# A change to a kernel

A Trainium2 kernel in Tile. Each change is traced through the code before it is run; then its result is given, and at the end why.

## The inputs

From the reference program:

~~~python
D_MODEL = 1024
BATCH = 1
SEQ = 1024
DEPTH = 1
GRID_W = 64
CTX_LEN = 256
GLA_HEADS = 4
GLA_DK = D_MODEL // 2
GLA_DV = D_MODEL
GLA_HK = GLA_DK // GLA_HEADS
GLA_HV = GLA_DV // GLA_HEADS
GLA_RANK = 16
GLA_GATE_NORM = 16.0
GLA_CHUNK = 64
CONV_CH = D_MODEL
CONV_K = 3
N_EXPERTS = 16
EC_CAPACITY = 2
D_EXPERT = 2 * D_MODEL
N_MOD = 6
EPS = 1e-6
P_IN = 2 * GLA_DK + 2 * GLA_DV + 2 * GLA_RANK + 3 * CONV_CH + 2 * D_MODEL
kernel_name = "hybrid_gla_shortconv_ecmoe_dit"
_drawn_inputs = setup_inputs
def setup_inputs(seed: int = 0) -> dict:
    key = jax.random.key(seed)
    ks = jax.random.split(key, 21)
    D = D_MODEL
    def nrm(k, shape, s):
        return jax.random.normal(k, shape, jnp.float32) * s
    return {
        "x": nrm(ks[0], (BATCH, SEQ, D), 1.0),
        "c": nrm(ks[1], (BATCH, D), 1.0),
        "ctx": nrm(ks[2], (BATCH, CTX_LEN, D), 1.0),
        "c_ctx": nrm(ks[3], (D,), 1.0),
        "w_ada": nrm(ks[4], (DEPTH, D, N_MOD * D), 0.5 * D ** -0.5),
        "b_ada": nrm(ks[5], (DEPTH, N_MOD * D), 0.01),
        "norm1_g": 1.0 + nrm(ks[6], (DEPTH, D), 0.05),
        "norm2_g": 1.0 + nrm(ks[7], (DEPTH, D), 0.05),
        "w_in": nrm(ks[8], (DEPTH, D, P_IN), D ** -0.5),
        "gla_w_a_up": nrm(ks[9], (DEPTH, 2, GLA_RANK, GLA_DK), GLA_RANK ** -0.5),
        "gla_b_a": nrm(ks[10], (DEPTH, 2, GLA_DK), 0.1),
        "gla_norm_g": 1.0 + nrm(ks[11], (DEPTH, GLA_HV), 0.05),
        "gla_w_o": nrm(ks[12], (DEPTH, GLA_DV, D), GLA_DV ** -0.5),
        "conv_w": nrm(ks[13], (DEPTH, CONV_K, CONV_CH), CONV_K ** -0.5),
        "conv_w_out": nrm(ks[14], (DEPTH, CONV_CH, D), CONV_CH ** -0.5),
        "merge_w_out": nrm(ks[15], (DEPTH, D, D), D ** -0.5),
        "router_w": nrm(ks[16], (DEPTH, D, N_EXPERTS), D ** -0.5),
        "exp_w_gate": nrm(ks[17], (DEPTH, N_EXPERTS, D, D_EXPERT), D ** -0.5),
        "exp_w_up": nrm(ks[18], (DEPTH, N_EXPERTS, D, D_EXPERT), D ** -0.5),
        "exp_w_down": nrm(ks[19], (DEPTH, N_EXPERTS, D_EXPERT, D), D_EXPERT ** -0.5),
        "final_g": 1.0 + nrm(ks[20], (D,), 0.05),
    }
def setup_inputs(seed=0):
    import zlib
    import numpy as np
    out = dict(_drawn_inputs(seed))
    spreads = {}
    factors = {'ctx': 5.584,
     'c_ctx': 8.0,
     'b_ada': 5.036,
     'norm2_g': 4.853,
     'gla_w_a_up': 2.853,
     'gla_b_a': 8.0,
     'gla_norm_g': 8.0}
    for name, (base, spread) in spreads.items():
        noise = np.random.default_rng([zlib.crc32(name.encode()), seed]).standard_normal(out[name].shape)
        drawn = base * np.exp(spread * noise) if base else spread * noise
        out[name] = __import__('jax').numpy.asarray(drawn.astype(out[name].dtype))
    for name, factor in factors.items():
        out[name] = (out[name] * factor).astype(out[name].dtype)
    return out
~~~

## The kernel

This version passes the check below. Parts that the changes do not touch are left out, as marked.

~~~python
from contextlib import ExitStack
import concourse.bass as bass
import concourse.tile as tile
from concourse import mybir
from concourse.masks import make_identity
from concourse._compat import with_exitstack
F32 = mybir.dt.float32
F32R = mybir.dt.float32r
I32 = mybir.dt.int32
U32 = mybir.dt.uint32
U8 = mybir.dt.uint8
BF16 = mybir.dt.bfloat16
AF = mybir.ActivationFunctionType
OP = mybir.AluOpType
AX = mybir.AxisListType
D = 1024
N = 1024
NCTX = 256
KT = 8
H = 4
DK = 128
DV = 256
C = 128
# ... lines 24 to 28 left out
O_Q, O_K, O_V, O_G, O_LR, O_U, O_BG, O_CG, O_RG, O_RC = 0, 512, 1024, 2048, 3072, 3104, 4128, 5152, 6176, 7200
@with_exitstack
def block_kernel(ctx: ExitStack, tc, x, c, cx, c_ctx, w_ada, b_ada, norm1_g, norm2_g, w_in, w_a_up, b_a,
# ... lines 32 to 34 left out
    V, S, G, T = nc.vector, nc.scalar, nc.gpsimd, nc.tensor
    x, cx, out = x[0], cx[0], out[0]
    w_ada, w_in, w_a_up, gla_w_o = w_ada[0], w_in[0], w_a_up[0], gla_w_o[0]
# ... lines 38 to 44 left out
    dram = ctx.enter_context(tc.tile_pool(name="dram", bufs=1, space=bass.MemoryType.DRAM))
    psum = ctx.enter_context(tc.tile_pool(name="psum", bufs=8, space=bass.MemoryType.PSUM))
    const = ctx.enter_context(tc.tile_pool(name="const", bufs=1))
# ... lines 48 to 58 left out
    def ps(name="ps"):
        return psum.tile([128, 512], F32, name=name, tag="ps")
# ... lines 61 to 63 left out
    def mm3(p, a, b, first, last):
        T.matmul(p, a[0], b[0], start=first, stop=False)
        T.matmul(p, a[0], b[1], start=False, stop=False)
        T.matmul(p, a[1], b[0], start=False, stop=last)
    def products(p, ab, w, first, last, again=False):
        seq = [q for a, b in ab for q in ((a[0], b[0]), (a[0], b[1]) if w == 0 else (a[1], b[0]))]
        seq += [(a[1], b[0]) if w == 0 else (a[0], b[1]) for a, b in ab]
        for i, (a, b) in enumerate(seq):
            T.matmul(p, a, b, start=first and i == 0, stop=last and i == len(seq) - 1, skip_group_check=again)
# ... lines 73 to 76 left out
    def drain(gen, n=None):
        i = 0
        while n is None or i < n:
            try:
                next(gen)
            except StopIteration:
                return True
            i += 1
        return False
    class Stream:
        def __init__(self, units, load, halve, ahead_load, ahead_split):
            self.u, self.load, self.halve = units, load, halve
            self.al, self.asp = ahead_load, ahead_split
            self.limit = len(units)
            self.nl = self.ns = self.nu = 0
            self.raw, self.out = {}, {}
        def fill(self, n=None):
            while self.nl < min(self.limit, self.ns + (n or (self.al(self.ns) if callable(self.al) else self.al))):
                self.raw[self.nl] = self.load(self.u[self.nl])
                self.nl += 1
        def get(self, ahead=None):
            i = self.nu
            self.nu += 1
            want = min(self.limit, i + 1 + (self.asp if ahead is None else ahead))
            while self.ns < want:
                self.fill()
                self.out[self.ns] = self.halve(self.u[self.ns], self.raw.pop(self.ns))
# ... lines 104 to 106 left out
    WRAW, WHL = 3, 3
    def w_load(u):
        src, nk, cols, scale = u
        raw = wts.tile([128, 1024], F32, name="wraw", tag="wraw", bufs=WRAW)
        nc.sync.dma_start(raw.rearrange("p (k c) -> p k c", k=nk), src.rearrange("(k p) c -> p k c", p=128))
        return raw
    def w_halve(u, raw):
        src, nk, cols, scale = u
        if scale == "merge":
            hi, lo = X("mwh"), X("mwl")
            return raw
        hi = wts.tile([128, 1024], F32R, name="whi", tag="whi", bufs=WHL)
        lo = wts.tile([128, 1024], F32R, name="wlo", tag="wlo", bufs=WHL)
        if scale == "dve":
            V.tensor_copy(hi, raw)
            V.tensor_sub(lo, raw, hi.bitcast(F32))
        elif scale is None:
            split(hi, lo, raw)
        else:
            for k in range(nk):
                q = slice(k * cols, (k + 1) * cols)
                S.activation(hi[:, q], raw[:, q], AF.Copy, scale=scale(k))
                V.scalar_tensor_tensor(lo[:, q], raw[:, q], scale(k), hi[:, q].bitcast(F32),
                                       op0=OP.mult, op1=OP.subtract)
        return lambda k: (hi[:, k * cols:(k + 1) * cols], lo[:, k * cols:(k + 1) * cols])
    units = []
    def uz(src, scale=None):
        units.append((src, 8, 128, scale))
    def um(src):
        units.append((src[0:512], 4, 256, None))
        units.append((src[512:1024], 4, 256, None))
    for k in range(KT):
        units.append((w_in[k * 128:(k + 1) * 128, O_V:O_V + 1024], 1, 1024, None))
    for h in range(H):
        uz(w_in[:, O_K + h * DK:O_K + (h + 1) * DK])
    for h in range(H):
# ... lines 143 to 145 left out
        for j in range(4):
            b_ = O_RG if h < 2 else O_RC
            j = 4 * (h % 2) + j
            uz(w_in[:, b_ + j * 128:b_ + (j + 1) * 128])
    for j in range(2):
        uz(w_in[:, O_U + j * 128:O_U + (j + 1) * 128])
    BASE = len(units)
    for j in range(8):
        uz(conv_w_out[:, j * 128:(j + 1) * 128])
    for f in range(2):
        for j in range(8):
            uz(gla_w_o[:, j * 128:(j + 1) * 128], lambda k: vcol("gn", k % 2))
    ws = Stream(units, w_load, w_halve, WRAW, 1)
    ws.limit = BASE
    def get_m():
        a, b = ws.get(2), ws.get(2)
# ... lines 162 to 164 left out
    def rstd_of(dst, ssq, n, cols, eng=None):
# ... lines 166 to 169 left out
        eng.tensor_scalar(a, ssq, 1.0 / n, EPS, op0=OP.mult, op1=OP.add)
# ... lines 171 to 173 left out
        eng.tensor_scalar(t, t, -0.5, 1.5, op0=OP.mult, op1=OP.add)
# ... lines 175 to 177 left out
    ones = const.tile([128, 128], F32, name="ones")
    V.memset(ones, 1.0)
# ... lines 180 to 189 left out
    for nm, ap in (("c", c.rearrange("a (r q) -> (a r) q", q=128)), ("cctx", c_ctx.rearrange("(r q) -> r q", q=128)),
                   ("b_ada", b_ada[:, :2 * D].rearrange("a (r q) -> (a r) q", q=128)),
                   ("g1", norm1_g.rearrange("a (r q) -> (a r) q", q=128)),
                   ("g2", norm2_g.rearrange("a (r q) -> (a r) q", q=128)),
                   ("conv", conv_w.rearrange("a w (r q) -> (a w r) q", q=128)),
# ... lines 195 to 201 left out
    T.transpose(vps[:, :128], vrow, ident)
    vec = const.tile([128, 128], F32, name="vec")
    V.tensor_copy(vec, vps[:, :128])
    def vcol(nm, i=0, n=1):
        return vec[:, VO[nm] + i:VO[nm] + i + n]
    cS = const.tile([128, 2, KT], F32, name="cS")
    sg_ = small.tile([128, 2 * KT], F32, name="sg_")
    S.activation(sg_, vec[:, 0:16], AF.Exp, scale=-1.0)
    V.tensor_scalar(sg_, sg_, 1.0, None, op0=OP.add)
    V.reciprocal(sg_, sg_)
    V.tensor_mul(cS.rearrange("p a b -> p (a b)"), sg_, vec[:, 0:16])
    gp, gpool = open_pool("gp", "right")
    gpool.tile([128, 56], F32, name="pad")
    hp, gw = open_pool("gw", "right")
    hpool = gw
    GB = 15
# ... lines 218 to 224 stand in the diff
        return xt
    def load_rows(src, t0, n):
# ... lines 227 to 233 stand in the diff
            rstd_of(rs, ssq, D, 1)
            V.tensor_scalar(xt, xt, rs, None, op0=OP.mult)
    def transposed(xs, k, p, o):
        for t, xt in enumerate(xs):
            T.transpose(p[:, o + t * 128:o + (t + 1) * 128], xt[:, k * 128:(k + 1) * 128], ident)
    def modulated(p, k, cond, hi, lo):
        w = hi.shape[1]
        y = g2("yt")
        g, b = G1[:, k, cond:cond + 1], mod[:, k, cond:cond + 1]
        if k % 2:
            V.tensor_scalar(y[:, :w], p, g, b, op0=OP.mult, op1=OP.add)
# ... lines 245 to 250 stand in the diff
        j = len(pairs)
        t = X("adaw", F32)
        t3 = t.rearrange("p (k c) -> p k c", k=8)
        for b in range(2):
            nc.sync.dma_start(t3[:, :, b * 128:(b + 1) * 128],
                              w_ada[:, b * D + j * 128:b * D + (j + 1) * 128].rearrange("(k p) c -> p k c", p=128))
        pairs.append(t3)
    load_pair()
    lrraw = hpool.tile([128, KT, 32], F32, name="lrraw")
    nc.sync.dma_start(lrraw, w_in[:, O_LR:O_LR + 32].rearrange("(k p) c -> p k c", p=128))
    ws.fill(1)
    load_pair()
    ws.fill(2)
# ... lines 264 to 268 left out
    smask = gpool.tile([128, N + 1], BF16, name="smask")
    G.memset(smask, 1.0)
    G.memset(smask[:, 0:N + 1:C], 0.0)
# ... lines 272 to 274 left out
    mod = const.tile([128, 16, 2], F32, name="mod")
    G1 = const.tile([128, KT, 2], F32, name="G1")
    cS32 = hpool.tile([128, KT, 32], F32, name="cS32")
    G.memset(cS32, 0.0)
    V.tensor_copy(cS32[:, :, 0:2], cS.rearrange("p a k -> p k a"))
    def ada_mm(j):
        p = ps()
# ... lines 282 to 288 stand in the diff
        p = ps()
        for b in range(2):
            T.transpose(p[:, b * 128:(b + 1) * 128], a[:, b * 128:(b + 1) * 128], ident)
        t = small.tile([128, 2, 2], F32, name="adat", tag="adat")
        V.tensor_reduce(t, p[:, :256].rearrange("p (b q c) -> p b c q", b=2, q=4)[:, :, 0:2, :], axis=AX.X, op=OP.add)
        V.tensor_tensor(mod[:, j:16:8, :], t, vec[:, VO["b_ada"] + j:VO["b_ada"] + 16:8, None].to_broadcast([128, 2, 2]),
                        op=OP.add)
        V.tensor_scalar(G1[:, j, :], mod[:, 8 + j, :], 1.0, vcol("g1", j), op0=OP.add, op1=OP.mult)
    def split_lr():
        for t, eng in ((lrh, 0), (lrl, 1)):
            t4 = t.rearrange("p (k a c) -> p k a c", k=8, a=4)
            if eng == 0:
                for k in range(KT):
                    S.copy(t4[:, k], lrraw[:, k, None, :].to_broadcast([128, 4, 32]))
            else:
                h4 = lrh.rearrange("p (k a c) -> p k a c", k=8, a=4)
                for k in range(KT):
                    V.tensor_tensor(t4[:, k], lrraw[:, k, None, :].to_broadcast([128, 4, 32]), h4[:, k].bitcast(F32),
                                    op=OP.subtract)
    hcX = [(q4("hch", F32R), q4("hcl", F32R)) for g in range(2)]
    hcT = [tuple(a[:, (k % 4) * 256:(k % 4 + 1) * 256] for a in hcX[k // 4]) for k in range(KT)]
    def ctx_in(k):
        p = ps()
        transposed(xc, k, p, 0)
        modulated(p[:, :NCTX], k, 1, *hcT[k])
# ... lines 314 to 328 left out
    for j in range(KT):
        if j + 2 < KT:
# ... lines 331 to 333 left out
        if j in (5, 6):
            xl2.append(load_into(war if j == 5 else wah.bitcast(F32), x, j - 1))
        if j >= 4:
            norm_rows(xl[j - 4:j - 3])
        if j + 1 < KT:
            a = ada_mm(j + 1)
        w = ws.get()
        for t in range(2):
            st = (hcT[j][0][:, t * 128:(t + 1) * 128], hcT[j][1][:, t * 128:(t + 1) * 128])
            for hf in range(2):
                wh, wl = w(0)
                mm3(pv[t][hf], st, (wh[:, hf * 512:(hf + 1) * 512], wl[:, hf * 512:(hf + 1) * 512]), j == 0, j == KT - 1)
            if t == 0 and j + 1 < KT:
                ada_cols(j + 1, a)
        mm3(plr[:, :NCTX], (lrh[:, j * 128:(j + 1) * 128], lrl[:, j * 128:(j + 1) * 128]), hcT[j], j == 0, j == KT - 1)
        if j + 1 < KT:
            ctx_in(j + 1)
    def lr_out(p, w, dst):
        S.copy(dst[0:32], p[0:32, :w])
        S.copy(dst[64:96], p[64:96, :w])
        th = g2("lr_t", F32R)
        S.copy(th[32:64, :w], p[32:64, :w])
        V.tensor_sub(dst[32:64], p[32:64, :w], th[32:64, :w].bitcast(F32))
    def low_rank(src, w, dst):
        p = ps()
        for k in range(KT):
            mm3(p[:, :w], (lrh[:, k * 128:(k + 1) * 128], lrl[:, k * 128:(k + 1) * 128]), src(k), k == 0, k == KT - 1)
        lr_out(p, w, dst)
    def decay_mm(lr, d, h, p):
        T.matmul(p, wa[:, d, h * 128:(h + 1) * 128], lr, start=True, stop=True)
    def decay_in(a, m, p, d, h):
        bcol = vcol("b_a", 4 * d + h)
        S.activation(a, p, AF.Abs, bias=bcol)
        V.tensor_scalar(m, p, bcol, 0.0, op0=OP.add, op1=OP.min)
    def after(e):
        o1 = small.tile([128, 1], F32, name="o1", tag="o1")
        V.tensor_scalar(o1, e[:, 0:1], 0.0, 1.0, op0=OP.mult, op1=OP.add)
        return o1
    def scan(out, m, mk, d):
        if d == 0:
            V.tensor_tensor_scan(out, mk, m, 0.0, op0=OP.mult, op1=OP.add)
        else:
            V.tensor_tensor_scan(out[:, ::-1], mk[:, ::-1], m[:, ::-1], 0.0, op0=OP.mult, op1=OP.add)
    lrc = hpool.tile([96, NCTX], F32R, name="lrc")
    SCX = gpool.tile([128, 2, H, DV], F32, name="SCX")
    one_n = ones[:, 0:1].to_broadcast([128, NCTX])
    ea = xl[2:4]
    ema = SCX.rearrange("p d h e -> p d (h e)")
    def ctx_decay():
# ... lines 383 to 393 left out
        for d in range(2):
            S.activation(ea[d], ea[d], AF.Exp, scale=-1.0)
# ... lines 396 to 404 left out
        for d in range(2):
# ... lines 406 to 408 left out
            for h in range(H):
                q = slice(h * 256, (h + 1) * 256)
                S.activation(ea[d][:, q], ea[d][:, q], AF.Exp, scale=-1.0 / 16, bias=bl[:, h:h + 1])
# ... lines 412 to 421 left out
    for t in range(2):
        xl2.append(load_into(xc[t], x, 6 + t))
    hT = [None] * 8
    hX = [(X(f"hTh{q}"), X(f"hTl{q}")) for q in range(4)]
    def hs(k, a, b):
        o = (k % 2) * 1024
        return hX[k // 2][0][:, o + a:o + b], hX[k // 2][1][:, o + a:o + b]
    def latent_half(xs, f):
# ... lines 430 to 436 stand in the diff
    for h in range(H):
        wk = ws.get()
        if h % 2 == 0:
            pks.append(ps())
        pk = pks[h // 2][:, (h % 2) * 256:(h % 2 + 1) * 256]
        for k in range(KT):
            mm3(pk, wk(k), hcT[k], k == 0, k == KT - 1)
        drain(lh, 2)
        norm_rows(xl2[h:h + 1])
    vcx.append(value_out(1, xl[1]))
    def ctx_states():
        for h in range(H):
            pt = ps()
            for d in range(2):
                for t in range(2):
                    T.transpose(pt[:, (2 * d + t) * 128:(2 * d + t + 1) * 128],
                                ea[d][:, h * 256 + t * 128:h * 256 + (t + 1) * 128], ident)
            kd = g2("kdc")
# ... lines 455 to 457 left out
            for d in range(2):
                for t in range(2):
                    T.matmul(pu[:, d * 256:(d + 1) * 256], kd[:, (2 * d + t) * 128:(2 * d + t + 1) * 128], vcx[t][:, h * DV:(h + 1) * DV],
# ... lines 461 to 463 left out
    lrx = gpool.tile([96, N], F32R, name="lrx")
# ... lines 465 to 467 left out
    low_rank(lambda k: hs(k, 0, 512), 512, lrx[:, 0:512])
    drain(cd, 1)
    drain(lh, 2)
    def tokens(p, w, t2):
        for b in range(2):
            t = 2 * t2 + b
            for g in range(2):
                mmw(p[:, b * 256:(b + 1) * 256], [(hs(k, t * 128, (t + 1) * 128), w(k)) for k in range(4 * g, 4 * g + 4)],
                    1, g == 0, g == 1)
    def value_block(wv, vt, t2):
        p = ps()
        tokens(p, wv, t2)
        S.copy(vt[t2 // 2][:, (t2 % 2) * 512:(t2 % 2 + 1) * 512], p)
# ... lines 481 to 487 left out
    low_rank(lambda k: hs(k, 512, 1024), 512, lrx[:, 512:1024])
    drain(cd)
    og_d = dram.tile([8, 128, N], F32, name="og_d")
    sig_d = dram.tile([2, 8, 128, N], F32, name="sig_d")
    MID, LAST = (C // 2 - 1, C // 2), (C - 1, 0)
    def head_decay(h, E, RC, S0):
        am, pp = [], []
        for d in range(2):
# ... lines 496 to 500 left out
            am.append((a, m))
        for d in range(2):
            S.activation(am[d][0], am[d][0], AF.Exp, scale=-1.0)
        o1 = after(am[1][0])
        yield
        for d in range(2):
# ... lines 507 to 509 left out
            scan(a, m, smask[:, d:N + d], d)
            b3 = a.rearrange("p (c s) -> p c s", s=C)
            mid, last = b3[:, :, MID[d]], b3[:, :, LAST[d]]
# ... lines 513 to 521 left out
            V.tensor_tensor(m3, b3, mid[:, :, None].to_broadcast([128, NCH, C]), op=OP.subtract)
            RC.append(r)
            yield
        for d in range(2):
            a, m = am[d]
            r = RC[d]
            S.activation(r, r, AF.Exp, scale=1.0 / 16)
            S.activation(a, m, AF.Exp, scale=1.0 / 16)
            S.activation(m, m, AF.Exp, scale=-1.0 / 16)
            E.append((a, m))
        yield
    def head_start(h, RC, S0):
        for d in range(2):
            r = RC[d]
            s0 = gw.tile([128, DV], F32, name="s0", tag="sf" if d == 0 else "s0b", bufs=4 if d == 0 else 1)
            V.tensor_scalar(s0, SCX[:, d, h, :], r[:, NCH:], None, op0=OP.mult)
            S0.append(s0)
    def head_core(h, E, RC, S0, vtile, o, ssq):
        qin, kin = [E[0][0], E[1][0]], [E[0][1], E[1][1]]
        def decay_keys(d):
            kd = g4("kd")
            c0 = 0 if d == 0 else 1
            kd3, ki3 = kd.rearrange("p (c s) -> p c s", s=C), kin[d].rearrange("p (c s) -> p c s", s=C)
            V.tensor_tensor(kd3[:, c0:c0 + NCH - 1], ki3[:, c0:c0 + NCH - 1],
                            RC[d][:, c0:c0 + NCH - 1, None].to_broadcast([128, NCH - 1, C]), op=OP.mult)
            return kd
        def to_tokens(kd, kt, lo_, hi_):
            p = ps()
            for c_ in range(lo_, hi_):
                T.transpose(p[:, (c_ % 4) * 128:(c_ % 4 + 1) * 128], kd[:, c_ * 128:(c_ + 1) * 128], ident)
            S.copy(kt[:, lo_ * 128:hi_ * 128], p[:, (lo_ % 4) * 128:(lo_ % 4 + hi_ - lo_) * 128])
        def outer(kt, c_, p):
            T.matmul(p, kt[:, c_ * 128:(c_ + 1) * 128], vtile(c_), start=True, stop=True)
        def update(d, c_, p, s_in, s_out):
            V.scalar_tensor_tensor(s_out, s_in, RC[d][:, c_:c_ + 1], p, op0=OP.mult, op1=OP.add)
# ... lines 557 to 564 left out
        SB = [sb_[c_ // 4][:, (c_ % 4) * 256:(c_ % 4 + 1) * 256] for c_ in range(NCH - 1)] + [S0[1]]
        for g in ((7, 6), (5, 4), (3, 2), (1,)):
            p = ps()
            for i, c_ in enumerate(g):
                outer(ktb, c_, p[:, i * 256:(i + 1) * 256])
            for i, c_ in enumerate(g):
                update(1, c_, p[:, i * 256:(i + 1) * 256], SB[c_], SB[c_ - 1])
# ... lines 572 to 578 left out
        def scores(j2):
            pa = ps()
            for d in range(2):
                for j in range(2):
                    c_ = 2 * j2 + j
                    T.matmul(pa[:, (2 * d + j) * 128:(2 * d + j + 1) * 128], kin[d][:, c_ * 128:(c_ + 1) * 128],
                             qin[d][:, c_ * 128:(c_ + 1) * 128], start=True, stop=True)
            for d in range(2):
                V.copy_predicated(AFZ[d], maskf if d == 0 else maskb, pa[:, d * 256:(d + 1) * 256])
            A = gw.tile([128, 256], F32, name="A", tag="A", bufs=2)
            V.tensor_add(A, AFZ[0], AFZ[1])
            return A
        def forward(j2):
            p = ps()
            cs = [c_ for c_ in (2 * j2, 2 * j2 + 1) if c_ < NCH - 1]
            for i, c_ in enumerate(cs):
                outer(ktf, c_, p[:, i * 256:(i + 1) * 256])
            for i, c_ in enumerate(cs):
                sn = gw.tile([128, DV], F32, name="sf", tag="sf", bufs=4)
                update(0, c_, p[:, i * 256:(i + 1) * 256], SF[c_], sn)
                SF.append(sn)
        A = scores(0)
        yield
        forward(0)
        for j2 in range(4):
# ... lines 604 to 606 left out
            for j in range(2):
                c_ = 2 * j2 + j
                pp = p[:, j * 256:(j + 1) * 256]
                T.matmul(pp, A[:, j * 128:(j + 1) * 128], vtile(c_), start=True, stop=False)
                T.matmul(pp, qin[0][:, c_ * 128:(c_ + 1) * 128], SF[c_], start=False, stop=False)
                T.matmul(pp, qin[1][:, c_ * 128:(c_ + 1) * 128], SB[c_], start=False, stop=True)
            oo = o[j2 // 2][:, (j2 % 2) * 512:(j2 % 2 + 1) * 512]
            S.copy(oo, p)
            for j in range(2):
                sq = gw.tile([128, DV], BF16, name="sqo", tag="sqo", bufs=1)
                S.activation(sq, oo[:, j * 256:(j + 1) * 256], AF.Square, accum_out=ssq[:, 2 * j2 + j:2 * j2 + j + 1])
            if j2 < 3:
                forward(j2 + 1)
            A = An
        yield
    def gate_block(which, j, f, w):
        p = ps()
        for i, _ in enumerate(products(p, [(w(k), hs(k, f * 512, (f + 1) * 512)) for k in range(KT)], 0, True, True)):
            if i == 11:
                yield
        sgm = g2("sgm")
        S.activation(sgm, p, AF.Sigmoid)
        nc.gpsimd.dma_start(sig_d[which, j, :, f * 512:(f + 1) * 512], sgm)
        yield
    def gates(h):
        for j in range(4):
            w = ws.get()
            for f in range(2):
                yield from gate_block(0 if h < 2 else 1, 4 * (h % 2) + j, f, w)
    def og_store(h, o, f):
        for j in range(2):
            p = ps()
            for t in range(4):
                T.transpose(p[:, t * 128:(t + 1) * 128], o[f][:, t * 256 + j * 128:t * 256 + (j + 1) * 128], ident)
# ... lines 641 to 646 stand in the diff
        hd = head_decay(h, E, RC, S0)
        if h:
            drain(hd, 1)
            wv = get_m()
            vt = [g4("v0"), None]
        for t2 in range(0 if h else 2, 4):
            if t2 == 2:
                vt[1] = g4("v1")
            value_block(wv, vt, t2)
            drain(hd, 1)
            if t2 == 0 and late:
                late.pop()()
        drain(hd)
        vtile = lambda t: vt[t // 4][:, (t % 4) * 256:(t % 4 + 1) * 256]
        for b in range(2):
            wqk = ws.get()
            for f in range(2):
                p = ps()
                for i, _ in enumerate(products(p, [(wqk(k), hs(k, f * 512, (f + 1) * 512)) for k in range(KT)], 0, True, True)):
                    if h == 0 and b == 1 and i % 6 == 5:
                        drain(cs_, 1)
                for d in range(2):
                    e = E[d][b][:, f * 512:(f + 1) * 512]
# ... lines 670 to 673 left out
        if h == 0:
            drain(cs_)
        head_start(h, RC, S0)
        o = [g4("o0"), g4("o1")]
        ssq = small.tile([128, NCH], F32, name="ssq_o", tag="ssq_o")
        core = head_core(h, E, RC, S0, vtile, o, ssq)
        gt = gates(h)
# ... lines 681 to 686 stand in the diff
        def scale_store(f, h=h, o=o, rs=rs):
            for t in range(4 * f, 4 * f + 4):
                os_ = o[f][:, (t % 4) * 256:(t % 4 + 1) * 256]
                V.tensor_scalar(os_, os_, rs[:, t:t + 1], None, op0=OP.mult)
            og_store(h, o, f)
        late.append(lambda f_=scale_store: (f_(0), f_(1)))
    pu0 = {}
    for i in range(2):
        w = ws.get()
        for f in range(2):
            pu0[i, f] = p = ps()
            mmw(p, [(w(k), hs(k, f * 512, (f + 1) * 512)) for k in range(KT)])
        if late:
            late.pop()()
    close(hp)
    close(gp)
    yp, ypool = open_pool("yp", "right")
    cp, cpool = open_pool("cp", "right")
# ... lines 705 to 762 stand in the diff
    def whole(*raw):
        hi = wts.tile([128, 1024], F32R, name="whi", tag="whi", bufs=WHL)
        lo = wts.tile([128, 1024], F32R, name="wlo", tag="wlo", bufs=WHL)
        w_ = 1024 // len(raw)
        for i, r in enumerate(raw):
            split(hi[:, i * w_:(i + 1) * w_], lo[:, i * w_:(i + 1) * w_], r)
        return part(hi, lo), part(hi, lo, 512)
    raws = {}
    def pair_load(n):
        if n < len(PAIRS) and n not in raws:
            b_, jp = PAIRS[n]
            raws[n] = [w_load((w_in[:, b_ + j * 128:b_ + (j + 1) * 128], 8, 128, None)) for j in (2 * jp, 2 * jp + 1)]
    def weights_side(n, A):
        if n >= len(PAIRS):
            return
        a, b = raws[n]
        A[1, 1], A[1, 2] = whole(a)
        yield
        s_ = cpool.tile([128, 1024], F32, name="s12", tag="s12", bufs=1)
        V.tensor_tensor(s_[:, :512], b[:, :512], b[:, 512:], op=OP.add)
        V.tensor_sub(s_[:, 512:], s_[:, :512], a[:, :512])
        A["s1"], A["s2"] = whole(s_)
        yield
        V.tensor_sub(b[:, :512], a[:, :512], b[:, :512])
        V.tensor_sub(a[:, 512:], a[:, 512:], s_[:, 512:])
        A["s3"], A["s4"] = whole(b[:, :512], a[:, 512:])
        yield
        w3 = cpool.tile([128, 2, 512], F32R, name="w3", tag="w3", bufs=1)
        split(w3[:, 0], w3[:, 1], b[:, 512:])
        A[2, 2] = part(w3[:, 0], w3[:, 1])
        pair_load(n + 1)
        yield
    def tk(n):
        if n in TT:
            hi, lo = TT[n]
# ... lines 798 to 847 stand in the diff
                s_ = t2_("u")
                S.copy(s_, p)
            else:
                V.tensor_tensor(s_, p, s_, op=OP.add)
            us[i, f] = s_
        return finish
    def times(p, s_, o):
        if s_ is not None:
            V.tensor_tensor(s_, p, s_, op=OP.add)
            p = s_
        V.tensor_tensor(o, p, o, op=OP.mult)
    def fin_cg(jp):
        def finish(i, f, p, s_):
# ... lines 861 to 867 stand in the diff
            us[i, f] = cvt
        return finish
    def fin_bg(jp):
        def finish(i, f, p, s_):
            times(p, s_, us[i, f])
            nc.gpsimd.dma_start(cv_d[2 * jp + i, :, f * 512:(f + 1) * 512], us[i, f])
        return finish
    def fin_g(jp):
        ot = {}
        for i, f in ((0, 0), (1, 1), (0, 1), (1, 0)):
            ot[i, f] = t2_("ot")
            nc.gpsimd.dma_start(ot[i, f], og_d[2 * jp + i, :, f * 512:(f + 1) * 512])
        def finish(i, f, p, s_):
# ... lines 881 to 889 stand in the diff
    cvT = [[None, None], [None, None]]
    def cv_load():
        for f in range(2):
            for g in range(2):
                hi, lo = cvT[g][f] = (Y("cvh"), Y("cvl"))
                for k in range(4):
                    t = t2_("cvt")
                    nc.gpsimd.dma_start(t, cv_d[4 * g + k, :, f * 512:(f + 1) * 512])
                    split(hi[:, k * 512:(k + 1) * 512], lo[:, k * 512:(k + 1) * 512], t)
                    yield
    def cv(k, f):
# ... lines 901 to 916 stand in the diff
    ogX = [[None, None], [None, None]]
    def og_load():
        for f in range(2):
            for g in range(2):
                hi, lo = X("ogh"), X("ogl")
                ogX[g][f] = (hi, lo)
                for k in range(4):
                    t = t2_("ogl")
# ... lines 925 to 930 left out
    for j in range(8):
        w = ws.get()
        for f in range(2):
            sgm = t2_("sgl")
            nc.gpsimd.dma_start(sgm, sig_d[1, j, :, f * 512:(f + 1) * 512])
            p = ps()
            mmw(p, [(w(k), cv(k, f)) for k in range(KT)])
            V.tensor_tensor(sgm, p, sgm, op=OP.mult)
# ... lines 939 to 945 stand in the diff
        f, o_ = t // 4, (k % 4) * 512 + (t % 4) * 128
        return mgX[k // 4][f][0][:, o_:o_ + 128], mgX[k // 4][f][1][:, o_:o_ + 128]
    MW = {}
    def merge_weights(nb):
        for kk in range(2):
            hi, lo = X("mwh"), X("mwl")
            MW[nb, kk] = (hi, lo)
            for q in range(2):
                raw = wts.tile([128, 2, 512], F32, name="wraw", tag="wraw", bufs=WRAW)
                r_ = kk * 512 + q * 256
                nc.sync.dma_start(raw, merge_w_out[r_:r_ + 256, nb * 512:(nb + 1) * 512].rearrange("(k p) c -> p k c", p=128))
                V.tensor_tensor(raw, raw, gt1[:, None, nb * 512:(nb + 1) * 512].to_broadcast([128, 2, 512]), op=OP.mult)
                split(hi[:, q * 1024:(q + 1) * 1024], lo[:, q * 1024:(q + 1) * 1024], raw.rearrange("p a b -> p (a b)"))
                yield
    for f in range(2):
        if f == 1:
            nc.gpsimd.dma_start(gt1, mod_d[0:1, :].to_broadcast([128, D]))
            mw0 = merge_weights(0)
        for j in range(8):
            w = ws.get()
            sgm, pt = t2_("sgl"), t2_("pt")
# ... lines 967 to 969 left out
            mmw(p, [(w(k), og(k, f)) for k in range(KT)])
# ... lines 971 to 984 left out
    DOWN = ((0, 0), (0, 1), (0, 2), (1, 0), (1, 1), (1, 2), (0, 3), (1, 3))
    for e in range(NE):
        for nb in range(4):
            for src in (w_gate, w_up):
                for kk in range(2):
                    eunits.append(src[e, kk * 512:(kk + 1) * 512, nb * 512:(nb + 1) * 512])
        for n2, kk in DOWN:
            eunits.append(w_down[e, kk * 512:(kk + 1) * 512, n2 * 512:(n2 + 1) * 512])
# ... lines 993 to 1005 left out
    def e_load(src, raw=None, gate=None):
        if raw is None:
            raw = ring()
        if gate is not None:
            gate[0].tensor_copy(raw[:, 0:1], gate[1])
        nc.sync.dma_start(raw.rearrange("p (k c) -> p k c", k=4), src.rearrange("(k p) c -> p k c", p=128))
        return raw
    def e_halve(u, raw):
        hi, lo = (xpool.tile([128, 2048], F32R, name=n, tag="X", bufs=6) for n in ("ewh", "ewl"))
        if es.ns < 3:
            S.activation(hi, raw, AF.Copy, scale=one_t)
            first.append((hi, lo, raw))
        elif es.ns < 5 or es.ns >= len(eunits) - 2:
            for q in range(4):
                q = slice(q * 512, (q + 1) * 512)
                split(hi[:, q], lo[:, q], raw[:, q])
        else:
            split(hi, lo, raw)
        return lambda k: (hi[:, k * 512:(k + 1) * 512], lo[:, k * 512:(k + 1) * 512])
    es = Stream(eunits, e_load, e_halve, lambda ns: RING + sum(ns <= i for i in SIDE), 2)
    es.limit = len(eunits) - 8
# ... lines 1027 to 1030 left out
    def e_first(*idx, gate=None):
        for i in idx:
            es.raw[i] = e_load(eunits[i], side() if i in SIDE else None, gate)
# ... lines 1034 to 1056 left out
    x1_d = dram.tile([N, D], F32, name="x1_d")
    h2_d = dram.tile([N, D], F32, name="h2_d")
    mrow = mpool.tile([32, 128], F32, name="mrow", tag="x1T", bufs=1)
    nc.gpsimd.dma_start(mrow[0:24], mod_d[1:4, :].rearrange("a (r q) -> (a r) q", q=128))
    nc.gpsimd.dma_start(mrow[24:32], final_g.rearrange("(r q) -> r q", q=128))
    wr = mpool.tile([128, KT, NE], F32, name="wr")
    nc.gpsimd.dma_start(wr, router_w.rearrange("(k p) e -> p k e", p=128))
    xh = [None] * 8
    def x_load(*ts):
        a = ts[0] * 128
        if len(ts) == 2:
            t2 = side().rearrange("p (a c) -> p a c", a=2)
            nc.sync.dma_start(t2, x[a:a + 256, :].rearrange("(a p) c -> p a c", p=128))
            xh[ts[0]], xh[ts[1]] = t2[:, 0], t2[:, 1]
        else:
            xh[ts[0]] = mpool.tile([128, D], F32, name="x1", tag="x1", bufs=1)
            nc.sync.dma_start(xh[ts[0]], x[a:a + 128, :])
    x_load(0, 1)
    x_load(2, 3)
    wr2 = mpool.tile([128, KT, 32], F32, name="wr2")
# ... lines 1077 to 1084 left out
    g2c = rp.tile([128, KT], F32, name="g2c")
    def router_weights():
        p = ps()
        T.transpose(p[:, :32], mrow, ident[:32, :32])
        V.tensor_copy(mc, p[:, :32])
        V.scalar_tensor_tensor(g2c, mc[:, 8:16], 1.0, vcol("g2", 0, 8), op0=OP.add, op1=OP.mult)
        V.tensor_tensor(wr2[:, :, :NE], wr, g2c[:, :, None].to_broadcast([128, KT, NE]), op=OP.mult)
        shb = mpool.tile([128, KT, 128], F32, name="shb", tag="h2", bufs=2)
        V.tensor_copy(shb, mc[:, 0:8, None].to_broadcast([128, KT, 128]))
# ... lines 1094 to 1096 left out
        for k in range(KT):
            T.matmul(p[:, :NE], shb[:, k], wr[:, k], start=(k == 0), stop=(k == KT - 1))
# ... lines 1099 to 1101 left out
    def finish_tile(t, xt):
        nc.gpsimd.dma_start(x1_d[t * 128:(t + 1) * 128, :], xt)
        sq = mpool.tile([128, D], BF16, name="sq2", tag="sq2", bufs=1)
        ssq = small.tile([128, 1], F32, name="ssq2", tag="ssq2")
        S.activation(sq, xt, AF.Square, accum_out=ssq)
        rs = small.tile([128, 1], F32, name="rs2", tag="rs2", bufs=4)
        rstd_of(rs, ssq, D, 1, G)
        yield
        yield
        xT = mpool.tile([128, D], F32, name="x1T", tag="x1T", bufs=1)
        for g in range(2):
            pt = ps()
            for k in range(4):
                kk = 4 * g + k
# ... lines 1116 to 1119 left out
        S.activation(h2, xt, AF.Copy, scale=rs)
# ... lines 1121 to 1133 left out
        V.scalar_tensor_tensor(lg, lg, rs, br, op0=OP.mult, op1=OP.add)
        mx = small.tile([128, 1], F32, name="mx", tag="mx")
        V.tensor_reduce(mx, lg, axis=AX.X, op=OP.max, negate=True)
        sm = small.tile([128, 1], F32, name="sm", tag="sm")
        S.activation(lg, lg, AF.Exp, bias=mx, accum_out=sm)
# ... lines 1139 to 1142 left out
        V.tensor_scalar(af, lg, sm, None, op0=OP.mult)
# ... lines 1144 to 1199 left out
    def step(n=3):
        for g in pend[:]:
            if drain(g, 1):
                pend.remove(g)
        for _ in range(n):
            drain(sg_, 1)
            drain(sa_, 1)
# ... lines 1207 to 1215 left out
        V.tensor_tensor(xx, p, xx, op=OP.add)
# ... lines 1217 to 1243 left out
    V.tensor_reduce(tcol, tmin, axis=AX.X, op=OP.min)
# ... lines 1245 to 1253 left out
    V.tensor_tensor_scan(cum.rearrange(flat), seg, sel.rearrange(flat), 0.0, op0=OP.mult, op1=OP.add)
# ... lines 1255 to 1315 left out
    V.tensor_scalar(one_g, tok[0][3], 0.0, 1.0, op0=OP.mult, op1=OP.add)
    def first_low(i):
        hi, lo, raw = first[i]
        for q in range(4):
            s_ = slice(q * 512, (q + 1) * 512)
# ... lines 1321 to 1344 left out
    def put(gen, *places):
        for where, b in places:
            where[b].append(lambda: drain(gen, 1))
    def hidden(e, nb, st):
        sg = ep.tile([128, 512], F32, name="sge", tag="sge", bufs=2)
# ... lines 1350 to 1359 left out
        hi, lo = (st["hd"][:, i, nb % 2] for i in range(2))
# ... lines 1361 to 1386 left out
        es.limit = len(eunits)
# ... lines 1388 to 1390 left out
    def row_sum(t):
        sq = ep.tile([128, D], BF16, name="sq3", tag="oh", bufs=1)
        S.activation(sq, xs[t], AF.Square, accum_out=ssq[:, t:t + 1])
# ... lines 1394 to 1398 left out
    def last_rows(n2, st):
# ... lines 1400 to 1402 left out
        sq = ep.tile([128, 512], F32, name="sq4", tag="sge", bufs=2)
# ... lines 1404 to 1413 left out
    with tc.manual_schedule(engines={mybir.EngineType.PE, mybir.EngineType.Activation, mybir.EngineType.DVE}):
        for g in range(NE * NB):
            e, b = divmod(g, NB)
            if b == 0:
# ... lines 1418 to 1421 left out
                if e + 1 < NE:
                    put(gather(e + 1), (post, g + 4), (pre, g + 6), (post, g + 7))
                    pre[g + 17].append(lambda e=e: lt.update(ei=expert_in(e + 1)))
                    for w_, b_ in ((pre, 17), (post, 17), (pre, 20), (post, 20)):
                        w_[g + b_].append(lambda: drain(lt["ei"], 1))
# ... lines 1427 to 1438 left out
            else:
                n2, kk = DOWN[b - 16]
# ... lines 1441 to 1463 left out
def kernel(**inputs):
# ... lines 1465 to 1469 left out
    for name in _INS:
        a = _np.ascontiguousarray(inputs[name])
        arrays[f"in_{name}_dram"] = a
        args.append(nc.dram_tensor(f"in_{name}_dram", a.shape, mybir.dt.from_np(a.dtype), kind="ExternalInput").ap())
# ... lines 1474 to 1478 left out
~~~

## The check

Each version is built for the chip and then run in the instruction-level simulator with its race detector on. The run must end, and the outputs must be finite and agree with the reference within bounds. A version can fail by a data race, a semaphore race, a deadlock, NaN or inf, wrong values, a read of memory that it has not written, or a refusal by the build. The simulator fills memory that was never written with NaN and refuses most reads of bytes that still belong to an earlier tile. Tile gives a tile its slot at its first write; tiles of one tag take their slots in the order in which the code first writes them, while other ready work may be reordered; a deadlock over slots is found when the kernel is built.

## Change 1, to the kernel above

~~~diff
--- before.py
+++ after.py
@@ -218,7 +218,7 @@
     def g4(name, dt=F32):
         return gw.tile([128, N], dt, name=name, tag="g4", bufs=GB)
     def g2(name, dt=F32):
-        return gw.tile([128, 512], dt, name=name, tag="g2", bufs=4)
+        return gw.tile([128, 512], dt, name=name, tag="g2", bufs=5)
     q4 = g4
     def load_into(xt, src, t):
         nc.sync.dma_start(xt, src[t * 128:(t + 1) * 128, :])
@@ -227,7 +227,7 @@
         return [load_into(q4("xt"), src, t0 + t) for t in range(n)]
     def norm_rows(xs):
         for xt in xs:
-            sq = gw.tile([128, D], BF16, name="sq", tag="g2", bufs=4)
+            sq = gw.tile([128, D], BF16, name="sq", tag="g2", bufs=5)
             ssq = small.tile([128, 1], F32, name="ssq_h", tag="ssq_h")
             S.activation(sq, xt, AF.Square, accum_out=ssq)
             rs = small.tile([128, 1], F32, name="rs_h", tag="rs_h")
@@ -245,6 +245,8 @@
         else:
             S.activation(y[:, :w], p, AF.Identity, bias=b, scale=g)
         split(hi, lo, y[:, :w])
+        return y
+    y_d = dram.tile([8, 128, N], F32, name="y_d")
     xc = load_rows(cx, 0, 2)
     pairs = []
     def load_pair():
@@ -282,7 +284,7 @@
         for k in range(KT):
             q = 32 * (k % 4)
             T.matmul(p[q:q + 32, :256], cS32[:, k], pairs[j][:, k], start=(k < 4), stop=(k >= 4))
-        a = hpool.tile([128, 256], F32, name="ada", tag="ada", bufs=2)
+        a = hpool.tile([128, 256], F32, name="ada", tag="A", bufs=2)
         V.tensor_copy(a, p[:, :256])
         return a
     def ada_cols(j, a):
@@ -430,7 +432,8 @@
         for k in range(KT):
             p = ps()
             transposed(xs, k, p, 0)
-            modulated(p, k, 0, *hs(k, f * 512, (f + 1) * 512))
+            y = modulated(p, k, 0, *hs(k, f * 512, (f + 1) * 512))
+            nc.gpsimd.dma_start(y_d[k, :, f * 512:(f + 1) * 512], y)
             yield
     lh = latent_half(xl, 0)
     pks = []
@@ -641,6 +644,28 @@
             st = g2("ogs")
             S.copy(st, p)
             nc.gpsimd.dma_start(og_d[2 * h + j, :, f * 512:(f + 1) * 512], st)
+    mod_d = dram.tile([4, D], F32, name="mod_d")
+    def later_modulation():
+        n = 0
+        for i in range(8):
+            acc = g2("acc")
+            c0 = 2 * D + i * 512
+            for k in range(KT):
+                raw = g2("raw2")
+                nc.sync.dma_start(raw, w_ada[k * 128:(k + 1) * 128, c0:c0 + 512])
+                yield
+                if k == 0:
+                    V.tensor_scalar(acc, raw, cS[:, 0, 0:1], None, op0=OP.mult)
+                else:
+                    V.scalar_tensor_tensor(acc, raw, cS[:, 0, k:k + 1], acc, op0=OP.mult, op1=OP.add)
+            brow = g2("brow")[0:1]
+            nc.sync.dma_start(brow, b_ada[:, c0:c0 + 512])
+            yield
+            p = ps()
+            T.matmul(p[0:1, :], ones[:, 0:1], acc, start=True, stop=True)
+            V.tensor_tensor(brow, p[0:1, :], brow, op=OP.add)
+            nc.gpsimd.dma_start(mod_d[i // 2:i // 2 + 1, (i % 2) * 512:(i % 2 + 1) * 512], brow)
+    lm = later_modulation()
     late = []
     for h in range(H):
         E, RC, S0 = [], [], []
@@ -681,6 +706,7 @@
         drain(core, 1)
         while not drain(gt, 1):
             drain(core, 1)
+            drain(lm, 1)
         drain(core)
         rs = small.tile([128, NCH], F32, name="rs_o", tag="rs_o")
         rstd_of(rs, ssq, DV, NCH)
@@ -705,58 +731,35 @@
     def Y(name):
         return ypool.tile([128, 2048], F32R, name=name, tag="Y", bufs=8)
     def t2_(name):
-        return cpool.tile([128, 512], F32, name=name, tag="t2", bufs=11)
-    mod_d = dram.tile([4, D], F32, name="mod_d")
-    onr = cpool.tile([128, 2], F32R, name="onr")
-    V.tensor_copy(onr, ones[:, 0:2])
-    def later_modulation():
-        for i in range(8):
-            acc = t2_("acc")
-            c0 = 2 * D + i * 512
-            for kk in range(4):
-                raw = cpool.tile([128, 2, 512], F32, name="raw2", tag="raw2", bufs=1)
-                nc.gpsimd.dma_start(raw, w_ada[kk * 256:(kk + 1) * 256, c0:c0 + 512].rearrange("(k p) c -> p k c", p=128))
-                for k2 in range(2):
-                    k = 2 * kk + k2
-                    if k == 0:
-                        V.tensor_scalar(acc, raw[:, 0], cS[:, 0, 0:1], None, op0=OP.mult)
-                    else:
-                        V.scalar_tensor_tensor(acc, raw[:, k2], cS[:, 0, k:k + 1], acc, op0=OP.mult, op1=OP.add)
-                yield
-            brow = cpool.tile([1, 512], F32, name="brow", tag="brow", bufs=1)
-            nc.gpsimd.dma_start(brow, b_ada[:, c0:c0 + 512])
-            ph = cpool.tile([128, 2, 512], F32, name="raw2", tag="raw2", bufs=1)
-            p = ps()
-            T.matmul(p[0:1, :], ones[:, 0:1], acc, start=True, stop=True)
-            V.tensor_tensor(brow, p[0:1, :], brow, op=OP.add)
-            nc.gpsimd.dma_start(mod_d[i // 2:i // 2 + 1, (i % 2) * 512:(i % 2 + 1) * 512], brow)
-            yield
-    lm = later_modulation()
+        return cpool.tile([128, 512], F32, name=name, tag="t2", bufs=14)
     cv_d = dram.tile([8, 128, N], F32, name="cv_d")
     og2_d = dram.tile([8, 128, N], F32, name="og2_d")
     TT = {n: (Y(f"t{n}h"), Y(f"t{n}l")) for n in (1, 2, 3)}
     def tokens_split():
+        y = {}
         for k in range(4):
-            y = {}
-            def cut(n, t):
+            for r, c_ in ((0, 1), (0, 0), (1, 1), (1, 0)):
+                y[k, r, c_] = t = t2_("yq")
+                nc.sync.dma_start(t, y_d[4 * r + k, :, c_ * 512:(c_ + 1) * 512])
+            def cut(n, t, k=k):
                 if n == 4:
                     hi, lo = hs(k, 512, 1024)
                 else:
                     hi, lo = (a[:, k * 512:(k + 1) * 512] for a in TT[n])
                 split(hi, lo, t)
-            for r, c_ in ((0, 1), (0, 0), (1, 1), (1, 0)):
-                t = y[r, c_] = t2_("yq")
-                hi, lo = hs(4 * r + k, c_ * 512, (c_ + 1) * 512)
-                V.tensor_tensor(t, hi.bitcast(F32), lo.bitcast(F32), op=OP.add)
-            t1 = t2 = y[0, 0]
-            V.tensor_sub(t1, y[0, 1], y[0, 0])
+            t1, t2, t3, t4 = y[k, 0, 0], y[k, 1, 1], y[k, 0, 1], y[k, 1, 0]
+            V.tensor_sub(t1, t3, t1)
+            V.tensor_sub(t3, t2, t3)
+            V.tensor_sub(t2, t2, t1)
             cut(1, t1)
-            V.tensor_sub(y[0, 1], y[1, 1], y[0, 1])
-            V.tensor_sub(t2, y[1, 1], t1)
             cut(2, t2)
-            cut(3, y[0, 1])
-            V.tensor_sub(y[1, 0], y[1, 0], t2)
-            cut(4, y[1, 0])
+            V.tensor_sub(t4, t4, t2)
+            yield
+            y[k] = (cut, t3, t4)
+        for k in range(4):
+            c_, t3, t4 = y[k]
+            c_(3, t3)
+            c_(4, t4)
             yield
     def part(hi, lo, o=0):
         return lambda k: (hi[:, o + k * 128:o + (k + 1) * 128], lo[:, o + k * 128:o + (k + 1) * 128])
@@ -798,50 +801,83 @@
             return lambda k: (hi[:, k * 512:(k + 1) * 512], lo[:, k * 512:(k + 1) * 512])
         r, c_ = n
         return lambda k: hs(4 * r + k, c_ * 512, (c_ + 1) * 512)
-    def pair(n, finish, beside):
+    def pair(n, finish, t_first=False):
         A, A_next = ops[n], ops.setdefault(n + 1, {})
         nxt_ = weights_side(n + 1, A_next)
         def prod(p, a, b, first=True):
             mmw(p, [(A[a](k), tk(b)(k)) for k in range(4)], 0, first, True, not first)
-            beside()
-        def snap(p):
-            t = t2_("snap")
+            for f in behind[:]:
+                f()
+            behind.clear()
+        def snap(p, name="snap"):
+            t = t2_(name)
             S.copy(t, p)
             return t
+        def later(f):
+            behind.append(f)
+        def step():
+            later(lambda: drain(nxt_, 1))
+        t = {}
+        def keep(n_, p):
+            later(lambda: t.update({n_: snap(p)}))
         b1, b2, b3 = ps(), ps(), ps()
-        prod(b1, (1, 1), (0, 0))
-        p1 = snap(b1)
-        prod(b2, (1, 2), (1, 0))
-        finish(0, 0, b2, p1)
-        drain(nxt_, 1)
-        prod(b1, "s2", 2, False)
-        u2 = snap(b1)
+        if not t_first:
+            prod(b1, (1, 1), (0, 0))
+            keep("p1", b1)
+            prod(b2, (1, 2), (1, 0))
+            step()
+            later(lambda: finish(0, 0, b2, t["p1"]))
+            prod(b1, "s2", 2, False)
+            keep("u2", b1)
+            prod(b3, "s1", 1)
+            keep("p5", b3)
+            step()
+            prod(b1, "s3", 3, False)
+            keep("u3", b1)
+            prod(b3, "s4", (1, 1), False)
+            step()
+            later(lambda: finish(1, 1, t["u3"], t["p5"]))
+            later(lambda: finish(0, 1, b3, t["u2"]))
+            prod(b1, (2, 2), (0, 1), False)
+            step()
+            later(lambda: finish(1, 0, b1, None))
+            return
+        prod(b1, "s2", 2)
+        keep("p6", b1)
         prod(b3, "s1", 1)
-        p5 = snap(b3)
-        drain(nxt_, 1)
+        keep("p5", b3)
         prod(b1, "s3", 3, False)
-        finish(1, 1, b1, p5)
+        prod(b2, (1, 1), (0, 0))
+        keep("p1", b2)
+        prod(b2, (1, 2), (1, 0), False)
+        def sums():
+            V.tensor_tensor(t["p5"], t["p5"], t["p1"], op=OP.add)
+            V.tensor_tensor(t["p6"], t["p6"], t["p1"], op=OP.add)
+            V.tensor_tensor(t["p5"], b1, t["p5"], op=OP.add)
+        later(sums)
+        later(lambda: finish(0, 0, b2, None))
         prod(b3, "s4", (1, 1), False)
-        finish(0, 1, b3, u2)
-        drain(nxt_, 1)
+        later(lambda: finish(1, 1, t["p5"], None))
+        later(lambda: finish(0, 1, b3, t["p6"]))
         prod(b1, (2, 2), (0, 1), False)
-        finish(1, 0, b1, None)
-        drain(nxt_, 1)
+        later(lambda: finish(1, 0, b1, t["p1"]))
+    behind = []
     PAIRS = [(b_, jp) for jp in range(4) for b_ in (O_U, O_CG, O_BG)][1:] + [(O_G, jp) for jp in range(4)]
     ops = {0: {}}
     pair_load(0)
     us = {}
+    order = tc.manual_schedule(engines={mybir.EngineType.PE, mybir.EngineType.Activation, mybir.EngineType.DVE})
+    order.__enter__()
+    ts = tokens_split()
+    w0 = weights_side(0, ops[0])
+    drain(ts, 4)
+    drain(w0, 1)
     for (i, f), p in pu0.items():
         us[i, f] = t2_("u")
         S.copy(us[i, f], p)
-    ts = tokens_split()
-    w0 = weights_side(0, ops[0])
-    drain(w0, 1)
-    drain(ts, 3)
-    drain(w0, 1)
-    drain(ts, 1)
-    drain(w0)
-    drain(ts)
+        drain(ts, 1)
+        if i or f:
+            drain(w0, 1)
     def fin_u(jp):
         def finish(i, f, p, s_):
             if s_ is None:
@@ -861,7 +897,7 @@
             j, u = 2 * jp + i, us[i, f]
             times(p, s_, u)
             cvt = t2_("cv")
-            V.tensor_scalar(cvt, u, vcol("conv", 8 + j), None, op0=OP.mult)
+            S.activation(cvt, u, AF.Copy, scale=vcol("conv", 8 + j))
             u3, c3 = u.rearrange("p (r w) -> p r w", w=64), cvt.rearrange("p (r w) -> p r w", w=64)
             V.scalar_tensor_tensor(c3[:, :, 1:], u3[:, :, :63], vcol("conv", j), c3[:, :, 1:], op0=OP.mult, op1=OP.add)
             V.scalar_tensor_tensor(c3[:, :, :63], u3[:, :, 1:], vcol("conv", 16 + j), c3[:, :, :63], op0=OP.mult, op1=OP.add)
@@ -881,9 +917,8 @@
             if s_ is not None:
                 V.tensor_tensor(s_, p, s_, op=OP.add)
                 p = s_
-            sg = t2_("sgg")
-            S.activation(sg, p, AF.Sigmoid)
-            V.tensor_tensor(sg, p, sg, op=OP.mult)
+            sg = s_ if s_ is not None else t2_("sgg")
+            S.activation(sg, p, AF.Silu)
             V.tensor_tensor(sg, sg, ot[i, f], op=OP.mult)
             nc.gpsimd.dma_start(og2_d[2 * jp + i, :, f * 512:(f + 1) * 512], sg)
         return finish
@@ -901,16 +936,14 @@
         return cvT[k // 4][f][0][:, (k % 4) * 512:(k % 4 + 1) * 512], cvT[k // 4][f][1][:, (k % 4) * 512:(k % 4 + 1) * 512]
     cl = cv_load()
     for n, (b_, jp) in enumerate(PAIRS):
-        left = [4]
-        def beside(n=n, left=left):
-            if n == len(PAIRS) - 1 and left[0]:
-                drain(cl, 1)
-                left[0] -= 1
-            elif n < len(PAIRS) - 1:
-                drain(lm, 1)
-        pair(n, {O_U: fin_u, O_CG: fin_cg, O_BG: fin_bg, O_G: fin_g}[b_](jp), beside)
-    drain(lm)
-    ws.limit = len(units)
+        last_ = n == len(PAIRS) - 1
+        if last_:
+            drain(cl, 4)
+            ws.limit = len(units)
+        pair(n, {O_U: fin_u, O_CG: fin_cg, O_BG: fin_bg, O_G: fin_g}[b_](jp), last_)
+    for f in behind:
+        f()
+    order.__exit__(None, None, None)
     ws.fill()
     drain(cl)
     P_d = dram.tile([8, 128, N], F32, name="P_d")
@@ -939,7 +972,7 @@
             nc.gpsimd.dma_start(P_d[j, :, f * 512:(f + 1) * 512], sgm)
             drain(ol, 1)
     drain(ol)
-    gt1 = cpool.tile([128, D], F32, name="gt1", tag="raw2", bufs=1)
+    gt1 = cpool.tile([128, D], F32, name="gt1", tag="s12", bufs=1)
     mgF = [[(Y("mgh"), Y("mgl")) for g in range(2)] for f in range(2)]
     mgX = [[mgF[f][g] for f in range(2)] for g in range(2)]
     def mg(k, t):
~~~

### Trace

**Step 1. Hunks in order.**
- `g2`: tag "g2" goes from 4 to 5 slots (+2 KiB), including `sq` in `norm_rows`.
- `modulated` now returns `y`; new DRAM tile `y_d` [8,128,1024].
- `ada` moves to tag "A", bufs=2.
- `latent_half` stores `y` to `y_d` from the gpsimd queue.
- `mod_d` and `later_modulation` move before the head loop, on g2 slots, with sync-queue loads and nine yields per `i`.
- The gate loop gains `drain(lm, 1)`.
- `t2_` goes to 14 slots; `raw2`, `brow` and `onr` leave `cpool`.
- `tokens_split` reads `y_d` and yields in two phases.
- `pair` defers work through `behind` and gains a `t_first` order; a manual schedule wraps PE, ACT and DVE.
- `fin_cg` scales on ACT; `fin_g` uses Silu.
- The final loop loses `beside` and `drain(lm)`; `gt1` moves to tag "s12".

**Step 2. Space and shapes.** In `gw`, g2 adds 2 KiB and `ada` (two slots of 256×4 bytes) gives back 2 KiB, since `hpool = gw` and tag "A" already has two [128,256] F32 slots. In `cpool`, three more t2 slots add 6 KiB; `raw2` (4 KiB), `brow` (2 KiB) and `onr` go. `gt1` needs 4 KiB and "s12" holds [128,1024] F32, also 4 KiB. Neither pool grows.

**Step 3. Does `y_d` hold what `tokens_split` wants?** `latent_half` writes `y_d[k, :, f*512:(f+1)*512]` for k = 0..7, f being its argument; all eight slices of a half come from one run of the generator. The drain of the second half lies in lines left out; `low_rank` over `hs(k, 512, 1024)` needs that half complete as well. The read uses `y_d[4*r+k, :, c_*512:...]`, the same rows and columns.
The differences: t1 = y01−y00, t3 = y11−y01, t2 = y11−t1, t4 = y10−t2. These are the four values of the old code. Each in-place write follows the last read of its old value.

**Step 4. t2 slots at the start.** `drain(ts, 4)` runs k = 0..3 and keeps t3, t4 of each. At k = 3 there are 6 kept tiles plus 4 new ones, 10 of 14. Then 8 kept plus four `u` tiles, with two freed by each further `drain(ts, 1)`. At most about 10 to 12 are live, so no cycle appears there.

**Step 5. `weights_side` timing.** For pair 0, `w0` is drained once and then three times (`if i or f`), four yields in all, so `A[2, 2]` exists. In an ordinary pair the four `step()` calls flush after `s2`, after `s3`, after `(2, 2)` and after the next pair's first product. The third sets `s3` and `s4`; the fourth sets `A[2, 2]`, which is used only in the next pair's last product. Every key is present in time.

**Step 6. PSUM snapshots in the ordinary order.** `prod` calls `mmw` first and then runs `behind`. `keep("p1", b1)` is flushed after the product on `b2`, before `prod(b1, "s2", 2, False)`. `u2` is flushed after the `b3` product and `u3` after `s4`, each before the next accumulation on `b1`. This order is right.

**Step 7. PSUM snapshots with `t_first`.** The last pair runs `prod(b2, (1, 1), (0, 0))`, `keep("p1", b2)`, `prod(b2, (1, 2), (1, 0), False)`. At the third call `mmw` adds the second product to `b2` before `for f in behind[:]` runs the snapshot. So `t["p1"]` holds P1+P2 instead of P1. `sums` adds it to `p5` and `p6`, and `finish(1, 0, b1, t["p1"])` uses it too. Three of the four blocks of the last O_G pair (jp = 3) come out wrong by P2: a finite error in `og2_d` rows 6 and 7. The other two snapshots, `p6` and `p5`, are flushed in time.

**Step 8. Does `later_modulation` finish?** Yields per `i`: eight in the k loop and one after `brow`, 9; for 8 values of `i`, 72. Reaching the final DMA needs a 73rd resume.
Resumes: the only printed one is `drain(lm, 1)` in `while not drain(gt, 1):`. `gates(h)` runs 4 values of j and 2 of f, and `gate_block` yields once at `i == 11` and once at its end: 16 yields per head. The 17th `drain(gt, 1)` returns True and ends the loop without its body. So there are 16 resumes per head and 64 over four heads.

First trip: resume 1 loads raw for i = 0, k = 0. Middle: after head 1, 32 resumes, three full `i` (27) plus five yields of i = 3. Last: resume 63 stops after the `brow` load of i = 6; resume 64 runs its matmul and store, `mod_d[3:4, 0:512]`, then loads raw for i = 7, k = 0 and stops. Eight yields and the last store remain.

**Step 9. Is there another drain?** The old `drain(lm)` before `ws.limit` is removed, and `beside`, which drained `lm` once per product, is removed as well. Nothing printed between `late.append`, the `pu0` loop, `close(hp)` and `order.__exit__` resumes `lm`. A later resume would also take g2 tiles from `gw`, closed by `close(hp)`. The unprinted lines are unchanged ones, and the old code had exhausted `lm` at the removed line.

Thus `mod_d[3:4, 512:1024]` (i = 7: row 7//2 = 3, half 1) has no writer.

**Step 10. Who reads it?** `nc.gpsimd.dma_start(mrow[0:24], mod_d[1:4, :]...)` reads rows 1 to 3 whole. Eight chunks of 128 per row: the missing half is partitions 20 to 23 of `mrow`, read from DRAM never written. `T.transpose(p[:, :32], mrow, ident[:32, :32])` then consumes it. `gt1` reads only row 0, which was complete at resume 19.

**Step 11. Remaining places.** g2 during the gates: `acc`, one or two raws or `brow`, plus `sgm` and `ogs`, against 5 slots; the raw is consumed on DVE at the next resume, so no cycle shows. `S.activation(cvt, u, AF.Copy, scale=vcol(...))` takes a per-partition scale, which the Trainium skill's ScalarE page allows for any ACTIVATE. Silu is in that page's function list. In `fin_g`, `sg = s_` makes the Silu in place over SBUF, one stream on one engine. `drain(cl, 4)` uses one `cvh`/`cvl` pair: six `TT` tiles plus two fill the eight Y slots. Behind it the `cv_d` reads are tracked as DRAM tile accesses.

**Step 12. Weighing.** Two faults are certain on every schedule: the unwritten quarter-tail of `mod_d`, read by the `mrow` load, and the late `p1` snapshot. The first is met while the kernel runs; the second shows only when outputs are compared. The forecast is a refusal or NaN report at the read of never-written `mod_d[3, 512:1024]`; it might be recorded as NaN instead, but its cause is the unwritten read.

Verdict before the run: it reads memory that it has not written, or goes out of bounds (chance of passing: 4 in 100).

### Result

The version produced NaN or inf.

~~~text
NonfiniteError: mod_d_1277 has 512 nan elements, 16.666666666666664%
~~~

## Trying a fix

Steps 8 to 10: mod_d_1277's 512 nan elements are mod_d[3, 512:1024], and 16.67% is 512 of the 3072 in rows 1 to 3. The repair exhausts lm while gw is open. Step 7's late p1 snapshot needs a product between the two on b2, so that is mended too.

~~~diff
--- before.py
+++ after.py
@@ -725,4 +725,5 @@
         if late:
             late.pop()()
+    drain(lm)
     close(hp)
     close(gp)
@@ -847,7 +848,7 @@
         prod(b3, "s1", 1)
         keep("p5", b3)
-        prod(b1, "s3", 3, False)
         prod(b2, (1, 1), (0, 0))
         keep("p1", b2)
+        prod(b1, "s3", 3, False)
         prod(b2, (1, 2), (1, 0), False)
         def sums():
~~~

The added drain gives the missing resumes, so the last store fills mod_d[3, 512:1024]; only acc and passing raws or brow need g2 slots. The snapshot of b2 now runs behind the s3 product, before P2 is added, while p6 is still saved before s3 changes b1. No pool grows. What remains is a fault hidden behind the NaN, such as Silu's values or a race over reordered slots; a pass is likelier. Chance of passing: 80 in 100.

The patched version passed the check.

The pass confirms that the store of the last half row is issued and that nothing else stops the check; the patched version was not run on a chip. Both hunks ran together, so the moved `p1` snapshot is not proven alone. `drain(lm)` cures the fault. In the order of the code the last nine resumes, 65 to 73, now come after the gate loop and the `pu0` loop.

## Why change 1 failed

By the code, a generator's tail runs only when the generator is resumed past its last yield, here on a 73rd resume; before the change, `drain(lm)` ensured it whatever the count. The NaN fill is the check's. A chip would load whatever the DRAM held into `mrow`, so it is harmed too (not run). For `p1`, the snapshot must precede the next product that is added to the elements it reads; formerly `snap` followed its product directly.

The trace in hindsight. Steps 8 to 10 decided it: 72 yields, 64 resumes, the unwritten half of row 3 and the `mrow` load as its reader all recount correctly. Step 12's "a refusal or NaN report" is settled as a NaN report, so the verdict named the right read but not the kind of failure that the check gave.

Step 4's "about 10 to 12" is loose: the count peaks at 10. Step 12's "quarter-tail" is loose too: the 512 unwritten elements are half of row 3, an eighth of `mod_d`.

The second fault, step 7's late `p1` snapshot, follows from the code, where `mmw` precedes the flush, but no run showed it. The patched version does not have it: `prod(b1, "s3", 3, False)` now comes between `keep("p1", b2)` and the second product on `b2`.

Step 3 leaned on left-out lines for the second half's drain.

To carry over. When a generator's draining moves to another loop and its final drain is removed, count its yields against the resumes: n yields need n + 1 resumes before the code after the last yield runs.
